# A change to a kernel

A Trainium2 kernel in raw Bass. Each change is traced through the code before it is run; then its result is given, and at the end why.

## The inputs

From the reference program:

~~~python
D_MODEL = 1024
BATCH = 1
SEQ = 256
DEPTH = 2
CTX_LEN = 256
GRID_W = 64
N_MIXERS = 2
N_HEADS = 8
HEAD_DIM = 64
V_DIM = 2 * HEAD_DIM
QK_WIDTH = N_HEADS * 2 * HEAD_DIM
V_WIDTH = N_HEADS * V_DIM
ROPE_THETA = 10000.0
ROPE_PAIRS = HEAD_DIM // 4
N_FOURIER_GROUPS = 4
FOURIER_GROUP = D_MODEL // N_FOURIER_GROUPS
D_FF = 2816
N_MOD = 9
Q_BLOCK = 128
EPS = 1e-6
N_ATTN_LAYERS = (DEPTH + N_MIXERS - 1) // N_MIXERS
N_FOURIER_LAYERS = DEPTH // N_MIXERS
DEPTH_2 = 1
CHUNK = 64
SB_BLOCK = 128
SB_HEADS = 8
SB_HEAD_DIM = 64
SB_WIDTH = SB_HEADS * SB_HEAD_DIM
RET_HEADS = 8
RET_QK_DIM = 64
RET_V_DIM = 128
RET_QK_WIDTH = RET_HEADS * RET_QK_DIM
RET_V_WIDTH = RET_HEADS * RET_V_DIM
IN_COLS = 3 * SB_WIDTH + 2 * RET_QK_WIDTH + 2 * RET_V_WIDTH
N_BRANCHES = 2
ROPE_BASE = 10000.0
N_GROUPS = 4
EXPERTS_PER_GROUP = 4
N_EXPERTS = N_GROUPS * EXPERTS_PER_GROUP
TOP_K_IN_GROUP = 2
D_FF_EXPERT = 512
_drawn_inputs = setup_inputs
def setup_inputs(seed=0):
    out = dict(first_inputs(seed))
    for name, value in second_inputs(seed + 1).items():
        if name != "x":
            out[name + "_2"] = value
    return out
def setup_inputs(seed=0):
    import zlib
    import numpy as np
    out = dict(_drawn_inputs(seed))
    spreads = {}
    factors = {'attn_q_g': 3.68,
     'attn_k_g': 4.026,
     'attn_lam_q1': 3.816,
     'attn_lam_k1': 5.071,
     'attn_lam_q2': 3.929,
     'attn_lam_k2': 8.0,
     'norm_mix_g_2': 2.679,
     'b_gate_2': 6.304,
     'ret_norm_g_2': 5.062,
     'norm_ffn_g_2': 3.184,
     'b_group_router_2': 4.149,
     'b_expert_router_2': 4.061,
     'norm_final_g_2': 2.841}
    for name, (base, spread) in spreads.items():
        noise = np.random.default_rng([zlib.crc32(name.encode()), seed]).standard_normal(out[name].shape)
        drawn = base * np.exp(spread * noise) if base else spread * noise
        out[name] = __import__('jax').numpy.asarray(drawn.astype(out[name].dtype))
    for name, factor in factors.items():
        out[name] = (out[name] * factor).astype(out[name].dtype)
    return out
~~~

## The kernel

This version passes the check below. Parts that the changes do not touch are left out, as marked.

~~~python
from contextlib import ExitStack
import numpy as np
import concourse.bass as bass
from concourse import mybir
F32 = mybir.dt.float32
F32R = mybir.dt.float32r
ALU = mybir.AluOpType
ACT = mybir.ActivationFunctionType
AX_X = mybir.AxisListType.X
P = 128
D = 1024
KD = D // P
SEQ = 256
CTX = 256
BOTH = SEQ + CTX
X_COLS = slice(CTX, BOTH)
D_FF = 2816
N_MOD = 9
# ... lines 19 to 23 left out
MOD_W = 256
MOD_UNITS = N_MOD * D // MOD_W
MOD_NEED = 2 * D // MOD_W
MOD_FIRST = 3 * D // MOD_W
MOD_BOTH = 2 * D // MOD_W
MOD_JOBS = 2 * MOD_UNITS - MOD_FIRST + MOD_BOTH
MOD_HELD = 2 * U
MOD_SHIFT = MOD_HELD // U
# ... lines 32 to 38 stand in the diff
GATE_TURN_AT = {5: (8,), 7: (9,), 10: (10, 11)}
N_EXPERTS = 16
# ... lines 41 to 44 left out
SLOTS = 5 * P
SLOTS_FIRST = 2 * P
# ... lines 47 to 75 left out
NORM_W = BOTH + 4
# ... lines 77 to 93 left out
N_VEC = _at
B_MOD = N_VEC
N_COLS = N_VEC + 2 * N_MOD * KD
# ... lines 97 to 100 left out
        at, n = CONST[name]
# ... lines 102 to 107 left out
    for name, half in (("rot16", 16), ("rot32", 32)):
# ... lines 109 to 114 left out
    before = (i[:, None] < i[None, :]).astype(np.float32)
# ... lines 116 to 185 left out
def build(nc, t, out):
# ... lines 187 to 191 left out
    with ExitStack() as ctx:
        place = [((nc.sbuf_base + 63) // 64) * 64]
        def sb(name, width, dt=F32, parts=P, at=None):
            where = place[0] if at is None else at
            if at is None:
                place[0] += 32 * -(-width // 8)
                assert place[0] <= 229344 - 32, (name, place[0])
            return nc.alloc_sbuf_tensor_at(name, [parts, width], dt, offset=where)
        def sem(name):
            return ctx.enter_context(nc.semaphore(name))
# ... lines 202 to 207 left out
        xs = sb("xs", KD * BOTH)
        nhi_at = place[0]
        nhi = sb("nhi", KD * NORM_W, F32R)
        nlo = sb("nlo", KD * NORM_W, F32R)
        cst = sb("cst", N_CONST)
        cols = sb("cols", N_COLS)
        csil = sb("csil", 16)
        modc = sb("modc", 3 * 72)
        acol = sb("acol", 3 * 24)
# ... lines 217 to 228 left out
        rstd = sb("rstd", BOTH)
        nt = sb("nt", 2 * BOTH)
        sg = sb("sg", 2 * BOTH)
        hf = sb("hf", 2 * BOTH)
        region = place[0]
        hhi = sb("hhi", KD * BOTH, F32R)
        hlo = sb("hlo", KD * BOTH, F32R)
        modw_at = place[0]
# ... lines 237 to 241 left out
        xraw = sb("xraw", 4 * D, at=region + 4 * KD * BOTH)
        MOD_BYTES = 4 * KD * MOD_W
        early_at = [hi_at + MOD_BYTES * m for m in range(4)] + [nhi_at + MOD_BYTES * m for m in range(4)]
# ... lines 245 to 250 stand in the diff
            def __call__(self, name, width, dt=F32, parts=P):
                x = sb(name, width, dt, parts, at=self.at)
# ... lines 253 to 255 left out
        A = At(region)
        QKW = SEQ + BOTH
        qk = A("qk", HEADS * QKW)
        vv = A("vv", 4 * D)
# ... lines 260 to 263 left out
        lamt = A("lamt", 2 * 64)
        lams = A("lams", 8)
# ... lines 266 to 278 left out
        A = At(region)
        A.at = modw_at
# ... lines 281 to 283 left out
        A = At(region)
# ... lines 285 to 298 left out
        A = At(region)
# ... lines 300 to 318 left out
        def bank(b, n=512, first=0, parts=slice(0, P)):
            return ps[parts, 512 * b + first:512 * b + first + n]
# ... lines 321 to 327 left out
        hhi_ready = sem("hhi_ready")
        hlo_ready = sem("hlo_ready")
# ... lines 330 to 335 stand in the diff
        mod_link = sem("mod_link")
        mod_jobs = sem("mod_jobs")
# ... lines 338 to 344 left out
        rstd_ready = sem("rstd_ready")
        nt_ready = sem("nt_ready")
        nhi_ready = sem("nhi_ready")
        nlo_ready = sem("nlo_ready")
        in_x = sem("in_x")
        in_vec = sem("in_vec")
        in_const = sem("in_const")
        vec_turned = sem("vec_turned")
        cols_ready = sem("cols_ready")
# ... lines 354 to 358 left out
        x_rows_turned = sem("x_rows_turned")
        x_turned = sem("x_turned")
# ... lines 361 to 372 left out
        def tn(name, n=0):
            if name not in TINY:
                TINY[name] = (sum(w for _, w in TINY.values()), n)
            at, n = TINY[name]
            assert n and at + n <= 160, name
            return tiny[:, at:at + n]
# ... lines 379 to 410 left out
        def const(name, cols_=None):
            at, n = CONST[name]
            return cst[:, at:at + (n if cols_ is None else cols_)]
# ... lines 414 to 420 left out
        def chunk(x, c, width=None, part=slice(0, BOTH)):
            width = width or (NORM_W if x is nhi or x is nlo else BOTH)
            w = (part.stop if part.stop is not None else width) - (part.start or 0)
            return x[:, bass.ds(c * width + (part.start or 0), w)]
# ... lines 425 to 454 left out
        def shift_of(c, s):
            at = 72 * c + 24 * s
            return modc[:, at:at + KD].unsqueeze(2).to_broadcast([P, KD, SHIFT_COLS])
        S = {}
        def stage_sem(name):
            if name not in S:
                S[name] = sem(name)
# ... lines 462 to 468 stand in the diff
                     "arg_done", "w_exp", "sbo_done", "sb_hi", "sb_lo",
# ... lines 470 to 476 stand in the diff
        def vector_rows():
            pairs = []
            for name, src in (("c", t["c"]), ("c_ctx", t["c_ctx"].rearrange("(a n) -> a n", a=1)),
# ... lines 480 to 482 left out
                n = src.shape[0] * src.shape[1] // P
                pairs.append((vrow[VEC[name]:VEC[name] + n, 0:P], src.rearrange("a (k p) -> (a k) p", p=P)))
            for half in range(2):
                for name, src in (("q_g", t["attn_q_g"]), ("k_g", t["attn_k_g"])):
                    pairs.append((vrow[VEC[name]:VEC[name] + 1, 64 * half:64 * half + 64], src))
# ... lines 488 to 496 left out
        def _(sp):
            def mod_unit(l, m, dst, landed_):
                sp.dma_start(dst.rearrange("p (k n) -> p k n", k=KD), k128(t["w_mod"][l])[:, :, bass.ds(m * MOD_W, MOD_W)]).then_inc(landed_, 16)
            def slab(r, u, nk, src, first=False):
                if not first:
                    sp.wait_ge(lo_ready, U * (r - 1) + u + 1)
                sp.dma_start(raw[:, u * SLOT:u * SLOT + nk * P].rearrange("p (k n) -> p k n", k=nk), src).then_inc(landed[u], 16)
            def cols_of(w, c):
                return k128(w)[:, :, bass.ds(c * P, P)]
            def first_slab(u):
# ... lines 507 to 517 stand in the diff
                first_unit(m)
            for u in range(2, U):
                first_slab(u)
            for m in range(MOD_NEED, MOD_FIRST):
                if m == MOD_FIRST - 1:
                    sp.wait_ge(x_rows_turned, 8)
                first_unit(m)
            sp.dma_start(cst[:, N_CONST_FIRST:], t["consts"][:, N_CONST_FIRST:]).then_inc(in_const, 16)
            sp.dma_start(head_rows[:, :], t["head_rows"]).then_inc(in_const, 16)
            MOD_CUTS = ((0, 1, 2, 3, 4), (0, 3, 4), (0, 3))
            def mod_load(r, u, lowest, jobs=range(MOD_JOBS - MOD_HELD)):
# ... lines 529 to 533 left out
                if job < 2 * MOD_BOTH:
                    q = job // 2
                    if job % 2 == 0:
                        if q >= 2:
                            sp.wait_ge(mod_jobs, 2 * (q - 1))
                        unit(0, MOD_FIRST + q, 2 * (q % 2))
                    return
                slot = (u - MOD_AHEAD) % U
                if job < 2 * MOD_BOTH + U:
                    if slot % 2:
                        sp.wait_ge(mod_first_done, MOD_NEED + 2)
                    else:
                        sp.wait_ge(mod_jobs, 2 * MOD_BOTH - 2 + slot)
                else:
                    sp.wait_ge(mod_jobs, U * r + (u - MOD_AHEAD - U + 1))
# ... lines 549 to 551 left out
            def ffn(name, w_gu, w_d, mods=False):
                at = 0
                for th, size in enumerate(THIRDS):
                    r0, rounds, _ = ph[f"{name}.up{th}"]
# ... lines 556 to 569 left out
                    r0, rounds, _ = ph[f"{name}.down{th}"]
# ... lines 571 to 578 left out
            def plain(name, w, c0, nk=KD, mods=False, after=None):
                r0, rounds, _ = ph[name]
# ... lines 581 to 656 left out
        def _(act):
            link_at = [0]
            def link(ins):
                link_at[0] += 1
                ins.then_inc(act_link, 1)
                act.wait_ge(act_link, link_at[0])
            def split_hi(r, u, nk, wait_done=True):
                act.wait_ge(landed[u], 16 * r + 16)
                if wait_done:
                    act.wait_ge(slab_done, U * (r - 1) + u + 1)
                nc.scalar.activation(hi[:, u * SLOT:u * SLOT + nk * P], raw[:, u * SLOT:u * SLOT + nk * P], ACT.Copy).then_inc(hi_ready, 1)
# ... lines 668 to 703 left out
            def mod_row_copy(m):
                act.wait_ge(mod_rows, m + 1)
                if m >= 2:
                    act.wait_ge(mod_first_done, m - 1)
                nc.scalar.activation(row_buffer(m)[:, 0:2 * MOD_W], bank(5 + m % 2), ACT.Copy).then_inc(mod_rows_copied, 1)
# ... lines 709 to 755 left out
            def square(s, T, k, after):
# ... lines 757 to 762 left out
                nc.scalar.activation(sq[:, (k % 2) * BOTH:(k % 2) * BOTH + T], chunk(xs, k, part=tok(T)), ACT.Square).then_inc(sq_ready, 1)
            def norm_root(s, T):
                act.wait_ge(var_ready, 2 * s + 2)
                nc.scalar.activation(rstd[:, 0:T], rv_[:, 0:T], ACT.Sqrt).then_inc(rstd_ready, 1)
            def norm_hi(s, T, shift, full=None, between=None):
                for k in range(KD):
                    if between:
                        between(k)
                    act.wait_ge(nt_ready, scaled_before(s) + k + 1)
                    src = nt[:, (k % 2) * BOTH:(k % 2) * BOTH + T]
                    if full is not None:
                        nc.scalar.activation(full[:, k * SEQ:(k + 1) * SEQ], src, ACT.Identity, bias=shift(k)[0]).then_inc(S["xf_ready"], 1)
                        if s == FOURIER_NORM:
                            continue
                    halves = list(zip(shift(k), (T - SEQ, 0)))
                    for b, at in halves:
                        ins = nc.scalar.activation(chunk(nhi, k, part=slice(BOTH - T + at, BOTH - T + at + SEQ)), src[:, at:at + SEQ], ACT.Identity, bias=b)
                    ins.then_inc(nhi_ready, 1)
            def norm(s, T, shift, full=None):
                norm_root(s, T)
                norm_hi(s, T, shift, full)
            def mod_shift(sets, s):
                return lambda k: [modc[:, 72 * c + 24 * s + k:72 * c + 24 * s + k + 1] for c in sets]
            def mod_late(s, c, part):
                return s, lambda k: acol[:, 24 * c + 8 * part + k:24 * c + 8 * part + k + 1], (c, part)
            act.dma_start(cst[:, 0:N_CONST_FIRST], t["consts"][:, 0:N_CONST_FIRST]).then_inc(in_const, 16)
            for dst, src in vector_rows():
                act.dma_start(dst, src).then_inc(in_vec, 16)
            act.wait_ge(cols_ready, 1)
            nc.scalar.activation(csil[:, :], cols[:, 0:16], ACT.Silu)
            nc.scalar.activation(csil_rows[:, :].rearrange("p (k n) -> p k n", k=KD)[:, :, 0:2], cols[:, 0:16].rearrange("p (c k) -> p k c", c=2),
# ... lines 794 to 812 stand in the diff
            def qk_square(n):
                h = n % HEADS
# ... lines 815 to 817 left out
                if n < HEADS:
                    src, dst = qk[:, h * QKW + SEQ:(h + 1) * QKW], sq[:, (h % 2) * BOTH:(h % 2 + 1) * BOTH]
                else:
                    src, dst = qk[:, h * QKW:h * QKW + SEQ], sq[:, (h % 2) * BOTH:(h % 2) * BOTH + SEQ]
                nc.scalar.activation(dst, src, ACT.Square).then_inc(S["qk_sq"], 1)
            def qk_root(i):
                x = slice(0, BOTH) if i == 0 else slice(BOTH, QKW)
# ... lines 825 to 828 left out
                    qk_root(0)
                qk_square(HEADS + c)
# ... lines 831 to 838 stand in the diff
                else:
                    act.wait_ge(slab_done, U * ph["v"][0] + 2 * c + 2)
                dst = vv[:, 2 * half * D:2 * (half + 1) * D].rearrange("p (t n) -> p t n", t=2)[:, :, c * 2 * P:(c + 1) * 2 * P]
                nc.scalar.activation(dst, bank(half).rearrange("p (t n) -> p t n", t=2), ACT.Copy).then_inc(evacuated, 1)
            def split_after(c, u):
                split_hi(ph["v"][0] + c // 2 + 1, 2 * (c % 2) + u, KD)
            for half in range(2):
                keep_v(0, half)
            for u in range(2):
                split_after(0, u)
            def exps(n):
                act.wait_ge(S["max_done"], n + 1)
                if n >= 2:
                    act.wait_ge(S["at_done"], n - 1)
                for c in range(2):
                    ti = 2 * (n % 2) + c
                    nc.scalar.activation(ee[:, ti * BOTH:(ti + 1) * BOTH], bank(4 + ti), ACT.Exp, bias=mx[:, ti:ti + 1],
                                         scale=0.125, accum_out=rsum[:, ti:ti + 1]).then_inc(S["exp_done"], 1)
            def turned_copy(n):
                h, q = n // 2, n % 2
                act.wait_ge(S["at_done"], n + 1)
                if h >= 2:
                    act.wait_ge(S["o_done"], h - 1)
                dst = aTs[h % 2][:, :].rearrange("p (k n) -> p k n", k=4)[:, :, q * P:(q + 1) * P]
                nc.scalar.activation(dst, bank(3).rearrange("p (k n) -> p k n", k=4), ACT.Copy).then_inc(S["at_copied"], 1)
            def o_square(h):
                act.wait_ge(S["o_copied"], h + 1)
# ... lines 866 to 869 left out
            def o_hi(h):
                act.wait_ge(S["on_full"], h + 1)
                nc.scalar.activation(chunk(nhi, h, part=slice(0, SEQ)), oT[:, h * SEQ:(h + 1) * SEQ], ACT.Copy).then_inc(S["on_hi"], 1)
# ... lines 873 to 966 left out
            for q in range(4):
                act.wait_ge(S["xt_turned"], q + 1)
                for h in range(2):
                    nc.scalar.activation((hf, sg)[q // 2][:, (2 * q % 4 + h) * SEQ:(2 * q % 4 + h + 1) * SEQ].rearrange("p (k f) -> p k f", k=2), turned_pair(q)[:, :, h], ACT.Square,
                                         accum_out=tn("ss", 8)[:, 2 * q + h:2 * q + h + 1]).then_inc(S["xt_sq"], 1)
                nc.scalar.activation(token_pair(uhi, q), turned_pair(q), ACT.Copy).then_inc(S["xt_hi"], 1)
            act.wait_ge(var_ready, 15)
            nc.scalar.activation(tn("rstd", 2), tn("inv", 2), ACT.Sqrt).then_inc(rstd_ready, 1)
            def gather_hi(k, first):
                act.wait_ge(S["g_ps"], (0 if first else KD) + k + 1)
                src = bank(k, SEQ) if first else bank(4 + k % 4, SLOTS - SLOTS_FIRST)
                at = k * SLOTS + (0 if first else SLOTS_FIRST)
                nc.scalar.activation(xghi[:, at:at + (SLOTS_FIRST if first else SLOTS - SLOTS_FIRST)], src, ACT.Copy,
                                     scale=col("norm_ffn", k)).then_inc(S["g_hi"], 1)
            for k in range(KD):
                gather_hi(k, True)
            act.wait_ge(S["sm_ps"], 1)
            nc.scalar.activation(smat[:, :], ps[:, 0:5 * SEQ], ACT.Copy).then_inc(S["sm_done"], 1)
# ... lines 985 to 989 left out
            def silu(s):
                act.wait_ge(moe_used, up_at(s) + 4)
                for b in blocks_of(s):
                    if s:
                        act.wait_ge(S["m_hidden"], blocks_before(s - 1) + len(blocks_of(s - 1)))
                    else:
                        act.wait_ge(S["ws_ready"], 1)
                    d = side_of(s, b)
                    nc.scalar.activation(sg[:, d * 512:(d + 1) * 512], bank(d), ACT.Silu, scale=wslot[:, 5 * b + 4:5 * b + 5]).then_inc(S["m_silu"], 1)
# ... lines 999 to 1003 left out
            def y_hi(p):
                for b in blocks_of(IN_GROUP * p):
                    act.wait_ge(moe_used, y_done(p))
                    for n in range(2):
                        at = side_of(IN_GROUP * p, b) * D + n * 512
# ... lines 1009 to 1011 left out
            for h in range(2):
                act.wait_ge(S["rt_max"], h + 1)
                nc.scalar.activation(tn("e", 8)[:, 4 * h:4 * h + 4], lg[:, 20 * h:20 * h + 4], ACT.Exp, bias=tn("negm", 2)[:, h:h + 1],
# ... lines 1015 to 1021 stand in the diff
                    i = up_at(s) + c - (UP_SLABS if s == N_EXPERTS else 0)
                    if s == 0 and (c < 5 or c >= UP_SLABS) or s == N_EXPERTS and c < UP_SLABS:
# ... lines 1024 to 1040 left out
            for n in range(2):
                for h in range(2):
                    act.wait_ge(S["x_added"], 6 + 2 * n + h + 1)
                    nc.scalar.activation((hf, sg)[n][:, h * 512:(h + 1) * 512], x_tok[:, h * D + n * 512:h * D + (n + 1) * 512], ACT.Square,
                                         accum_out=tn("ss", 8)[:, 2 * n + h:2 * n + h + 1]).then_inc(S["xt_sq"], 1)
# ... lines 1046 to 1048 left out
            nc.scalar.activation(tn("rstd", 2), tn("inv", 2), ACT.Sqrt).then_inc(rstd_ready, 1)
        @block.vector
        def _(dve):
            link_at = [0]
            def link(ins):
                link_at[0] += 1
                ins.then_inc(dve_link, 1)
                dve.wait_ge(dve_link, link_at[0])
            v = nc.vector
            def split_lo(r, u, nk):
                dve.wait_ge(hi_ready, U * r + u + 1)
                s = slice(u * SLOT, u * SLOT + nk * P)
                v.tensor_tensor(lo[:, s], raw[:, s], hi[:, s].bitcast(F32), ALU.subtract).then_inc(lo_ready, 1)
            def add_square(s, T, k):
                dve.wait_ge(sq_ready, KD * s + k + 1)
                acc, x = sqsum[:, 0:T], sq[:, (k % 2) * BOTH:(k % 2) * BOTH + T]
                if k == 1:
                    if s:
                        dve.wait_ge(sq_summed, s)
                    v.tensor_tensor(acc, sq[:, 0:T], x, ALU.add).then_inc(sq_used, 2)
                else:
                    dve.wait_ge(sq_used, (KD - 1) * s + k)
                    v.tensor_tensor(acc, acc, x, ALU.add).then_inc(sq_used, 1)
# ... lines 1072 to 1106 left out
            def late_split(name):
                r0, rounds, _ = ph[name]
# ... lines 1109 to 1217 left out
            def norm_var(s, T):
                dve.wait_ge(sq_summed, s + 1)
                v.tensor_scalar(rs[:, 0:T], bank(4, T), 1.0 / D, EPS, ALU.mult, ALU.add).then_inc(var_ready, 1)
                dve.wait_ge(var_ready, 2 * s + 1)
                v.reciprocal(rv_[:, 0:T], rs[:, 0:T]).then_inc(var_ready, 1)
            def norm_apply(s, T, gain, shift, split=True):
                dve.wait_ge(rstd_ready, s + 1)
                def lo_of(k):
                    dve.wait_ge(nhi_ready, splits_before(s) + k + 1)
                    for b, at in zip(shift(k), (T - SEQ, 0)):
                        part = slice(BOTH - T + at, BOTH - T + at + SEQ)
                        f = nt[:, (k % 2) * BOTH + at:(k % 2) * BOTH + at + SEQ]
                        ins = v.scalar_tensor_tensor(out=chunk(nlo, k, part=part), in0=f, scalar=b,
                                                     in1=chunk(nhi, k, part=part).bitcast(F32), op0=ALU.add, op1=ALU.subtract)
                    ins.then_inc(nlo_ready, 1)
                for k in range(KD):
                    if k >= 2 and split:
                        dve.wait_ge(nlo_ready, splits_before(s) + k - 1)
                    elif k >= 2:
                        dve.wait_ge(S["xf_ready"], k - 1)
                    for a, at in zip(gain(k), (T - SEQ, 0)):
                        ins = v.scalar_tensor_tensor(out=nt[:, (k % 2) * BOTH + at:(k % 2) * BOTH + at + SEQ],
                                                     in0=chunk(xs, k, part=slice(BOTH - T + at, BOTH - T + at + SEQ)), scalar=a,
                                                     in1=rstd[:, at:at + SEQ], op0=ALU.mult, op1=ALU.mult)
                    ins.then_inc(nt_ready, 1)
                    if k and split:
                        lo_of(k - 1)
                if split:
                    lo_of(KD - 1)
            def mod_late(s, c, part):
                return s, lambda k: acol[:, 24 * c + 8 * part + k:24 * c + 8 * part + k + 1], (c, part)
            def mod_gain(sets, s):
                return lambda k: [acol[:, 24 * c + 8 * s + k:24 * c + 8 * s + k + 1] for c in sets]
            def mod_shift(sets, s):
                return lambda k: [modc[:, 72 * c + 24 * s + k:72 * c + 24 * s + k + 1] for c in sets]
# ... lines 1253 to 1256 left out
            def take_mod(sets, l, b0, b1, last=True):
                for i, (k, cond) in enumerate(sets):
                    ins = v.tensor_tensor(modc[:, 72 * k + b0:72 * k + b1], modps[:, 72 * l + b0:72 * l + b1, cond],
                                          cols[:, B_MOD + 72 * l + b0:B_MOD + 72 * l + b1], ALU.add)
                    if i == len(sets) - 1:
# ... lines 1262 to 1273 stand in the diff
                                         1.0 if s == 1 else 0.5, None, ALU.mult))
            XC = ((0, 0), (1, 1))
# ... lines 1276 to 1299 stand in the diff
                dve.wait_ge(mod_first_done, MOD_FIRST)
                dve.wait_ge(mod_summed, ph["l0f1.down0"][0] * U - MOD_LAG)
                take_mod(XC, 0, 16, 24)
                dve.wait_ge(mod_copied, 2)
                gate_cols(XC, 0)
# ... lines 1305 to 1307 left out
            take_mod(XC, 0, 24, 40)
# ... lines 1309 to 1331 left out
            dve.wait_ge(in_const, 48)
            for i, name in enumerate(("q_g", "k_g")):
                v.tensor_scalar(rotg[:, i * P:(i + 1) * P], const("rot16"), col(name), None, ALU.mult)
            def qk_inverse(i):
                x = slice(0, BOTH) if i == 0 else slice(BOTH, QKW)
                dve.wait_ge(S["qk_summed"], HEADS * (i + 1))
                v.tensor_scalar(tq[0:2 * HEADS, x], bank(5 - i, BOTH if i == 0 else SEQ, parts=slice(0, 2 * HEADS)), 1.0 / 64, EPS, ALU.mult, ALU.add).then_inc(S["qk_var"], 1)
                dve.wait_ge(S["qk_var"], 2 * i + 1)
                v.reciprocal(tr[0:2 * HEADS, x], tq[0:2 * HEADS, x]).then_inc(S["qk_var"], 1)
            def qk_rope(h):
# ... lines 1342 to 1350 left out
                link(v.scalar_tensor_tensor(out=nt[:, 768:1024], in0=kx, scalar=col("k_g"), in1=const("cosA"), op0=ALU.mult, op1=ALU.mult))
                qx = qk[:, h * QKW:(h + 1) * QKW].rearrange("p (a n) -> p a n", a=3)[:, 0:3:2]
                v.tensor_tensor(qx, nt[:, 0:512].rearrange("p (a n) -> p a n", a=2), nt[:, 512:1024].rearrange("p (a n) -> p a n", a=2), ALU.add).then_inc(S["qk_roped"], 1)
# ... lines 1354 to 1359 left out
            qk_inverse(1)
            qk_rope(HEADS - 1)
# ... lines 1362 to 1368 stand in the diff
                kx = qk[:, h * QKW + 2 * SEQ:(h + 1) * QKW]
                b = 2 + 4 * (h % 2)
# ... lines 1371 to 1376 left out
                split_lo(ph["v"][0] + c // 2 + 1, 2 * (c % 2) + u, KD)
            for h in range(HEADS):
# ... lines 1379 to 1385 stand in the diff
            def rows_max(n):
                dve.wait_ge(S["s_done"], n + 1)
# ... lines 1388 to 1390 left out
                link(v.reduce_max(unit_cols(gqk4, n), ps[:, 512 * b:512 * (b + 2)].rearrange("p (c n) -> p c n", c=2), AX_X))
                v.tensor_scalar(unit_cols(mx, n), unit_cols(gqk4, n), -0.125, None, ALU.mult).then_inc(S["max_done"], 1)
            def weights(n):
# ... lines 1394 to 1400 left out
                v.scalar_tensor_tensor(out=e0, in0=e1, scalar=rsum2[:, 2 * q + 1:2 * q + 2], in1=e0, op0=ALU.mult, op1=ALU.add).then_inc(S["a_done"], 1)
            def o_copy(h):
                dve.wait_ge(S["o_done"], h + 1)
                v.tensor_copy(oT[:, h * SEQ:(h + 1) * SEQ], bank(value_bank(h), SEQ)).then_inc(S["o_copied"], 1)
            def o_inverse(i):
# ... lines 1406 to 1408 left out
                v.tensor_scalar(tq[0:HEADS, x], sums, 1.0 / P, EPS, ALU.mult, ALU.add).then_inc(S["on_var"], 1)
# ... lines 1410 to 1415 left out
            def o_lo(h):
                dve.wait_ge(S["on_hi"], h + 1)
                v.tensor_tensor(chunk(nlo, h, part=slice(0, SEQ)), oT[:, h * SEQ:(h + 1) * SEQ], chunk(nhi, h, part=slice(0, SEQ)).bitcast(F32), ALU.subtract).then_inc(S["on_lo"], 1)
# ... lines 1419 to 1616 left out
            dve.wait_ge(rstd_ready, 8)
            for h in range(2):
                link(v.scalar_tensor_tensor(out=l3[:, h], in0=bank(6 + h, 20), scalar=tn("rstd", 2)[:, h:h + 1], in1=rbias[:, :], op0=ALU.mult, op1=ALU.add))
            best(l3[:, :, 0:4], "group", "gmax").then_inc(S["rt_onehot"], 1)
            v.tensor_scalar(tn("negm", 2), tn("gmax", 2), -1.0, None, ALU.mult).then_inc(S["rt_max"], 2)
# ... lines 1622 to 1633 left out
            v.tensor_tensor(order[:, 1:4], tn("late", 3), slot_row("three"), ALU.add).then_inc(S["rt_order"], 1)
# ... lines 1635 to 1639 left out
            def place_tokens(a, b):
                for h in range(2):
                    v.tensor_scalar(pmat[:, h * SLOTS + a:h * SLOTS + b], slot_row("iota")[:, a:b], tn("slot", 2)[:, h:h + 1], None,
                                    ALU.is_equal).then_inc(S["rt_place"], 1)
            place_tokens(0, SLOTS_FIRST)
            place_tokens(SLOTS_FIRST, SLOTS)
            def gather_lo(k, first):
                dve.wait_ge(S["g_hi"], (0 if first else KD) + k + 1)
                src = bank(k, SEQ) if first else bank(4 + k % 4, SLOTS - SLOTS_FIRST)
                at = k * SLOTS + (0 if first else SLOTS_FIRST)
                at = slice(at, at + (SLOTS_FIRST if first else SLOTS - SLOTS_FIRST))
                v.scalar_tensor_tensor(out=xglo[:, at], in0=src, scalar=col("norm_ffn", k), in1=xghi[:, at].bitcast(F32),
                                       op0=ALU.mult, op1=ALU.subtract).then_inc(S["g_lo"], 1)
            for k in range(KD):
                gather_lo(k, True)
            def moe_split_lo(i):
                dve.wait_ge(moe_hi, i + 1)
                v.tensor_tensor(ring(False, i), raw_slab(i), ring(True, i).bitcast(F32), ALU.subtract).then_inc(moe_lo, 1)
            for i in range(2):
                moe_split_lo(i)
            spread = tn("spread", 32).rearrange("p (h j g) -> p h j g", h=2, j=4)
            link(v.tensor_tensor(spread, l3[:, :, 4:20].rearrange("p h (g j) -> p h j g", g=4), tn2("group", 4).unsqueeze(2).to_broadcast([P, 2, 4, 4]), ALU.mult))
            link(v.reduce_sum(tn2("in", 4), spread, AX_X))
# ... lines 1663 to 1674 stand in the diff
            link(v.tensor_tensor(tn2("one", 4), tn2("one", 4), tn2("g1", 1).to_broadcast([P, 2, 4]), ALU.mult))
            link(v.tensor_tensor(tn2("two", 4), tn2("two", 4), tn2("g2", 1).to_broadcast([P, 2, 4]), ALU.mult))
            v.tensor_copy(w5[:, :, 4:5], tn2("rstd", 1))
            v.tensor_tensor(w5[:, :, 0:4], tn2("one", 4), tn2("two", 4), ALU.add).then_inc(S["rt_weights"], 1)
            def slot_weights():
                w = wslot[:, :].rearrange("p (b n) -> p b n", n=5)
                dve.wait_ge(S["ws_ps"], 1)
                link(v.tensor_copy(w, bank(7, 25).rearrange("p (b n) -> p b n", n=5)))
                v.tensor_tensor(w[:, :, 0:4], w[:, :, 0:4], w[:, :, 4:5].to_broadcast([P, 5, 4]), ALU.mult).then_inc(S["ws_ready"], 1)
# ... lines 1684 to 1693 left out
            def hidden_lo(s):
                for n, b in enumerate(blocks_of(s)):
                    dve.wait_ge(S["mh_hi_done"], blocks_before(s) + n + 1)
                    at = hidden_at(s, b)
                    v.tensor_tensor(mh_lo[:, at:at + 512], bank(side_of(s, b)), mh_hi[:, at:at + 512].bitcast(F32), ALU.subtract).then_inc(S["mh_lo_done"], 1)
            def y_lo(p):
                for b in blocks_of(IN_GROUP * p):
                    for n in range(2):
                        at = side_of(IN_GROUP * p, b) * D + n * 512
                        dve.wait_ge(S["yo_hi"], 2 * b + n + 1)
                        v.tensor_tensor(ulo[:, at:at + 512], bank(y_bank(b) + n), uhi[:, at:at + 512].bitcast(F32), ALU.subtract).then_inc(S["yo_lo"], 1)
            def x_add(p, h):
                dve.wait_ge(S["sc_done"], 2 * p + h + 1)
                x = x_tok[:, h * D:(h + 1) * D]
                v.tensor_tensor(x, x, ps[:, 2 * 512:4 * 512], ALU.add).then_inc(S["x_added"], 1)
# ... lines 1709 to 1740 left out
                v.scalar_tensor_tensor(out=out_t[:, h * D:(h + 1) * D], in0=x_tok[:, h * D:(h + 1) * D], scalar=tn("rstd", 2)[:, h:h + 1],
                                       in1=gfin[:, :], op0=ALU.mult, op1=ALU.mult).then_inc(S["fin_out"], 1)
        @block.tensor
        def _(pe):
# ... lines 1745 to 1772 left out
            def rows_pairs(name, T, side=None):
                r0, rounds, _ = ph[name]
# ... lines 1775 to 1896 left out
            def norm_sum(s, T):
                pe.wait_ge(sq_used, (KD - 1) * (s + 1))
                pe.matmul(bank(4, T), const("ones"), sqsum[:, 0:T], start=True, stop=False)
                pe.wait_ge(sq_ready, KD * (s + 1))
                last = (KD - 1) % 2 * BOTH
                pe.matmul(bank(4, T), const("ones"), sq[:, last:last + T], start=False, stop=True).then_inc(sq_summed, 1)
            def normed(s):
                return lambda k: pe.wait_ge(nlo_ready, splits_before(s) + k + 1)
            def late(s):
                def chunk_ready(k):
                    if k == 4:
# ... lines 1908 to 1935 stand in the diff
            mod_first_turn(MOD_NEED - 1)
            ffn("l0f1", BOTH, 0, mods=True, squares=(1, BOTH))
# ... lines 1938 to 1940 left out
            def qk_sum(n):
                h = n % HEADS
                pe.wait_ge(S["qk_sq"], n + 1)
                w = const("half_sums")[:, 2 * HEADS * h:2 * HEADS * (h + 1)]
                if n < HEADS:
                    o, x = bank(5, parts=slice(0, 2 * HEADS)), sq[:, (h % 2) * BOTH:(h % 2 + 1) * BOTH]
# ... lines 1947 to 1959 left out
            pe.wait_ge(in_const, 48)
# ... lines 1961 to 2388 left out
~~~

## The check

Each version is built for the chip and then run in the instruction-level simulator with its race detector on. The run must end, and the outputs must be finite and agree with the reference within bounds. A version can fail by a data race, a semaphore race, a deadlock, NaN or inf, wrong values, a read of memory that it has not written, or a refusal by the build. The simulator fills memory that was never written with NaN and refuses most reads of bytes that still belong to an earlier tile. The race detector takes semaphore waits and drains, with what follows from them, as order. Queue order serves between TensorE's matmuls and transposes, except in the row-tile case below; on another engine it does not order a compute instruction's write after an earlier compute instruction's read, whatever the distance. It also counts as data races, when nothing orders them, two engines on one PSUM bank and 32-partition quadrant, reads included; two matmuls from different row tiles of one tiling mode into one bank and quadrant; and two Pool instructions in which different Q7 cores both read or both write the same 16 partitions, the cores being counted from each operand's start partition. A wait on an engine's compute instruction covers its earlier compute instructions. Most reads of SBUF or PSUM bytes last written under another tensor's name are refused, padding included.

## Change 1, to the kernel above

~~~diff
--- before.py
+++ after.py
@@ -32,7 +32,7 @@
 MOD_SCALED = 6
 MOD_AHEAD = 5
 MOD_LAG = 3
-MOD_EARLY = 4
+MOD_EARLY = 6
 ROW_TILES = 4
 GATE_ROWS_AT = {3: 8, 4: 9, 6: 10, 7: 11}
 GATE_COPY_AT = {1: (8,), 2: (9,), 3: (10, 11)}
@@ -245,6 +245,7 @@
         early_at += [modw_at + MOD_BYTES, modw_at + 3 * MOD_BYTES, region + MOD_BYTES, region + 4 * KD * BOTH + MOD_BYTES]
         mod_early = [sb(f"mod_early{m}", KD * MOD_W, at=early_at[m]) for m in range(MOD_FIRST)]
         vrow = sb("vrow", 3 * P, at=region)
+        x_rstd = [sb(f"x_rstd{i}", 4 * BOTH, at=at) for i, at in enumerate((region, modw_at))]
         class At:
             def __init__(self, start):
                 self.at = start
@@ -330,6 +331,7 @@
         mod_landed = [sem(f"mod_landed{s}") for s in range(U)]
         slot_landed = [sem(f"slot_landed{m}") for m in range(MOD_FIRST)]
         mod_first_done = sem("mod_first_done")
+        first_gain = sem("first_gain")
         mod_rows = sem("mod_rows")
         mod_rows_copied = sem("mod_rows_copied")
         mod_scaled = sem("mod_scaled")
@@ -462,7 +464,7 @@
             return S[name]
         for name in ("in_lam", "v_done", "qk_summed", "in_dft", "in_dec0", "in_dec1", "in_router", "router_scaled",
                      "qk_sq", "qk_rot", "qk_roped", "qk_ss", "qk_var", "qk_rstd", "qk_done", "s_done", "max_done", "exp_done",
-                     "a_done", "at_done", "at_copied", "o_done", "o_copied", "lam_sum", "lam_exp",
+                     "a_done", "at_done", "at_copied", "o_done", "o_copied", "lam",
                      "on_sq", "on_ss", "on_spread", "on_var", "on_rstd", "on_full", "on_hi", "on_lo",
                      "xf_ready", "y_done", "y_copied", "f_done", "f_hi", "f_lo",
                      "rot_ps", "rot_done", "z_done", "sp_done", "lk_done", "suf_done",
@@ -470,7 +472,7 @@
                      "rs_done", "rw_done", "ro_done", "ro_spread", "ro_sq", "ro_ss", "ro_var", "ro_rstd", "ro_full", "ro_hi", "ro_lo",
                      "gate_raw", "gate_done", "mix_full", "mix_hi", "mix_lo",
                      "xt_turned", "xt_sq", "xt_hi", "xt_lo", "rt_ps", "rt_max", "rt_onehot", "rt_counts",
-                     "rt_order", "rt_place", "rt_exp", "rt_e2in", "rt_e2", "rt_weights", "ws_ps", "ws_ready", "sm_ps", "sm_done",
+                     "rt_order", "rt_place", "rt_exp", "rt_e2", "rt_weights", "ws_ps", "ws_ready", "sm_ps", "sm_done",
                      "g_ps", "g_hi", "g_lo", "m_silu", "m_hidden", "m_turned", "mh_hi_done", "mh_lo_done",
                      "yo_hi", "yo_lo", "sc_done", "x_added", "fin_out"):
             stage_sem(name)
@@ -507,11 +509,11 @@
                 slab(0, u, KD, cols_of(t["ffn1_w_gu"][0], u // 2 + (D_FF // P if u % 2 else 0)), first=True)
             def first_unit(m):
                 mod_unit(0, m, mod_early[m][:, :], slot_landed[m])
-            for m in range(MOD_EARLY):
-                first_unit(m)
             for i, src in enumerate((t["ctx"], t["x"])):
                 for h in range(2):
                     sp.dma_start(xraw[:, (2 * i + h) * D:(2 * i + h + 1) * D], src[0, h * P:(h + 1) * P, :]).then_inc(in_x, 16)
+            for m in range(MOD_EARLY):
+                first_unit(m)
             for u in range(2):
                 first_slab(u)
             for m in range(MOD_EARLY, MOD_NEED):
@@ -794,19 +796,31 @@
                                  ACT.Silu).then_inc(csil_ready, 1)
             act.wait_ge(eps_ready, 1)
             nc.scalar.activation(rootc[:, :], epsc[:, :], ACT.Sqrt)
-            for m in range(MOD_EARLY):
-                mod_row_copy(m)
             act.wait_ge(x_turned, 8)
             for k in range(KD):
                 square(0, BOTH, k, 0)
-            mod_row_copy(MOD_EARLY)
-            act.wait_ge(mod_first_done, MOD_EARLY)
+                if k in (2, 4, 6):
+                    mod_row_copy(k // 2 - 1)
+            mod_row_copy(3)
+            mod_row_copy(4)
+            norm_root(0, BOTH)
+            mod_row_copy(5)
             for u in range(2):
                 split_hi(0, u, KD, wait_done=False)
-                mod_row_copy(MOD_EARLY + 1 + u)
-            norm_root(0, BOTH)
-            mod_row_copy(MOD_NEED - 1)
-            norm_hi(0, BOTH, mod_shift((0, 1), 0), between=lambda k: split_hi(0, 2, KD, wait_done=False) if k == 5 else None)
+            mod_row_copy(6)
+            mod_row_copy(7)
+            def first_hi(k):
+                if k == 0:
+                    act.wait_ge(first_gain, 1)
+                src = x_rstd[k // 4][:, k % 4 * BOTH:(k % 4 + 1) * BOTH]
+                for c in range(2):
+                    ins = nc.scalar.activation(chunk(nhi, k, part=slice(c * SEQ, (c + 1) * SEQ)), src[:, c * SEQ:(c + 1) * SEQ], ACT.Identity,
+                                               bias=modc[:, 72 * c + k:72 * c + k + 1], scale=acol[:, 24 * c + k:24 * c + k + 1])
+                ins.then_inc(nhi_ready, 1)
+            for k in range(KD):
+                first_hi(k)
+                if k == 4:
+                    split_hi(0, 2, KD, wait_done=False)
             split_hi(0, 3, KD, wait_done=False)
             ffn("l0f1", BOTH, squares=(1, BOTH), mods=True)
             norm(1, BOTH, mod_shift((0, 1), 1))
@@ -831,8 +845,8 @@
             plain("k", mods=MOD_SHIFT, side=qk_square)
             plain("q", side=q_side)
             qk_root(1)
-            act.wait_ge(S["lam_sum"], 1)
-            nc.scalar.activation(lams[:, 2:4], lams[:, 0:2], ACT.Exp).then_inc(S["lam_exp"], 1)
+            act.wait_ge(S["lam"], 1)
+            nc.scalar.activation(lams[:, 2:4], lams[:, 0:2], ACT.Exp).then_inc(S["lam"], 1)
             def keep_v(c, half):
                 if half == 0:
                     act.wait_ge(S["v_done"], c + 1)
@@ -1015,7 +1029,7 @@
                                      accum_out=tn("sum", 2)[:, h:h + 1]).then_inc(S["rt_exp"], 1)
             for i in range(2, 5):
                 moe_split_hi(i)
-            act.wait_ge(S["rt_e2in"], 1)
+            act.wait_ge(S["rt_e2"], 1)
             nc.scalar.activation(tn("e2", 2), tn("d", 2), ACT.Exp).then_inc(S["rt_e2"], 1)
             for s in range(N_EXPERTS + 1):
                 for c in range(STEP_SLABS):
@@ -1262,12 +1276,17 @@
                         ins.then_inc(mod_copied, 1)
                     else:
                         link(ins)
-            def gain_cols(sets, l, s):
-                for k, _ in sets:
-                    link(v.scalar_tensor_tensor(out=acol[:, 24 * k + 8 * s:24 * k + 8 * s + 8],
+            def gain_cols(sets, l, s, signal=None):
+                for i, (k, _) in enumerate(sets):
+                    ins = (v.scalar_tensor_tensor(out=acol[:, 24 * k + 8 * s:24 * k + 8 * s + 8],
                                                 in0=modc[:, 72 * k + 24 * s + 8:72 * k + 24 * s + 16], scalar=1.0,
                                                 in1=cols[:, VEC["norm_g"] + 24 * l + 8 * s:VEC["norm_g"] + 24 * l + 8 * s + 8],
                                                 op0=ALU.add, op1=ALU.mult))
+                    if signal is not None and i == len(sets) - 1:
+                        ins.then_inc(signal, 1)
+                        dve.wait_ge(signal, 1)
+                    else:
+                        link(ins)
             def gate_cols(sets, s):
                 for k, _ in sets:
                     link(v.tensor_scalar(gcol[:, 24 * k + 8 * s:24 * k + 8 * s + 8], modc[:, 72 * k + 24 * s + 16:72 * k + 24 * s + 24],
@@ -1276,24 +1295,45 @@
             v.memset(csil_rows[:, :], 0.0)
             link(v.memset(zcol[:, :], 0.0))
             v.memset(epsc[:, :], EPS).then_inc(eps_ready, 1)
-            dve.wait_ge(vec_turned, 1)
-            v.tensor_copy(cols[:, :], bank(6, N_COLS)).then_inc(cols_ready, 1)
             for i in range(8):
                 dve.wait_ge(x_rows_turned, i + 1)
                 half, tc = i % 2, i // 2
                 dst = xs[:, :].rearrange("p (k n) -> p k n", k=KD)[:, 4 * half:4 * half + 4, tc * P:(tc + 1) * P]
                 v.tensor_copy(dst, bank(i % 4).rearrange("p (k n) -> p k n", k=4)).then_inc(x_turned, 1)
+            dve.wait_ge(vec_turned, 1)
+            v.tensor_copy(cols[:, :], bank(6, N_COLS)).then_inc(cols_ready, 1)
             for k in range(1, KD - 1):
                 add_square(0, BOTH, k)
             norm_var(0, BOTH)
+            dve.wait_ge(rstd_ready, 1)
+            for k in range(KD):
+                v.tensor_tensor(x_rstd[k // 4][:, k % 4 * BOTH:(k % 4 + 1) * BOTH], chunk(xs, k), rstd[:, :], ALU.mult)
             for u in range(2):
                 split_lo(0, u, KD)
             dve.wait_ge(mod_first_done, MOD_NEED)
             dve.wait_ge(cols_ready, 1)
             take_mod(XC, 0, 0, 16)
             dve.wait_ge(mod_copied, 1)
-            gain_cols(XC, 0, 0)
-            norm_apply(0, BOTH, mod_gain((0, 1), 0), mod_shift((0, 1), 0))
+            gain_cols(XC, 0, 0, first_gain)
+            def first_scale(k):
+                src = x_rstd[k // 4][:, k % 4 * BOTH:(k % 4 + 1) * BOTH]
+                for c in range(2):
+                    f = src[:, c * SEQ:(c + 1) * SEQ]
+                    ins = v.tensor_scalar(nt[:, (k % 2) * BOTH + c * SEQ:(k % 2) * BOTH + (c + 1) * SEQ], f, acol[:, 24 * c + k:24 * c + k + 1],
+                                          modc[:, 72 * c + k:72 * c + k + 1], ALU.mult, ALU.add)
+                ins.then_inc(nt_ready, 1)
+            def first_lo(k):
+                dve.wait_ge(nhi_ready, k + 1)
+                dve.wait_ge(nt_ready, k + 1)
+                v.tensor_tensor(chunk(nlo, k, part=slice(0, BOTH)), nt[:, (k % 2) * BOTH:(k % 2 + 1) * BOTH],
+                                chunk(nhi, k, part=slice(0, BOTH)).bitcast(F32), ALU.subtract).then_inc(nlo_ready, 1)
+            for k in range(KD):
+                if k >= 2:
+                    dve.wait_ge(nlo_ready, k - 1)
+                first_scale(k)
+                if k:
+                    first_lo(k - 1)
+            first_lo(KD - 1)
             for u in range(2, U):
                 split_lo(0, u, KD)
             def first_gates():
@@ -1362,7 +1402,7 @@
             dve.wait_ge(S["in_lam"], 80)
             lam2 = lamv[:, :].rearrange("p (a b n) -> p a b n", a=2, b=2)
             link(v.tensor_tensor(lamt[:, :].rearrange("p (a n) -> p a n", a=2), lam2[:, :, 0, :], lam2[:, :, 1, :], ALU.mult))
-            v.reduce_sum(lams[:, 0:2], lamt[:, :].rearrange("p (a n) -> p a n", a=2), AX_X).then_inc(S["lam_sum"], 1)
+            v.reduce_sum(lams[:, 0:2], lamt[:, :].rearrange("p (a n) -> p a n", a=2), AX_X).then_inc(S["lam"], 1)
             def qk_head(h):
                 q_ = qk[:, h * QKW:h * QKW + SEQ]
                 kc = qk[:, h * QKW + SEQ:h * QKW + 2 * SEQ]
@@ -1379,7 +1419,7 @@
                 qk_head(h)
             for u in range(2):
                 split_after(0, u)
-            dve.wait_ge(S["lam_exp"], 1)
+            dve.wait_ge(S["lam"], 2)
             link(v.tensor_tensor(lams[:, 4:5], lams[:, 3:4], lams[:, 2:3], ALU.subtract))
             link(v.tensor_scalar(lams[:, 5:6], lams[:, 4:5], -LAM_INIT, None, ALU.add))
             link(v.tensor_scalar(gqk[:, 0:1], col("sub_g"), 1.0 - LAM_INIT, None, ALU.mult))
@@ -1663,12 +1703,12 @@
             link(best(tn2("in", 4), "one", "v1"))
             link(v.scalar_tensor_tensor(out=tn2("in", 4), in0=tn2("one", 4), scalar=-BIG, in1=tn2("in", 4), op0=ALU.mult, op1=ALU.add))
             link(best(tn2("in", 4), "two", "v2"))
-            v.tensor_tensor(tn("d", 2), tn("v2", 2), tn("v1", 2), ALU.subtract).then_inc(S["rt_e2in"], 1)
+            v.tensor_tensor(tn("d", 2), tn("v2", 2), tn("v1", 2), ALU.subtract).then_inc(S["rt_e2"], 1)
             for i in range(2, 5):
                 moe_split_lo(i)
             w5 = tn2("w5", 5)
             dve.wait_ge(S["rt_exp"], 2)
-            dve.wait_ge(S["rt_e2"], 1)
+            dve.wait_ge(S["rt_e2"], 2)
             link(v.scalar_tensor_tensor(out=tn("den", 2), in0=tn("e2", 2), scalar=1.0, in1=tn("sum", 2), op0=ALU.add, op1=ALU.mult))
             link(v.reciprocal(tn("g1", 2), tn("den", 2)))
             link(v.tensor_tensor(tn("g2", 2), tn("g1", 2), tn("e2", 2), ALU.mult))
@@ -1908,28 +1948,25 @@
                         norm_sum(s, SEQ)
                     pe.wait_ge(nlo_ready, splits_before(s) + k + 1)
                 return chunk_ready
+            pe.wait_ge(in_const, 16)
+            pe.wait_ge(in_x, 64)
+            for i in range(8):
+                half, tc = i % 2, i // 2
+                if i >= 4:
+                    pe.wait_ge(x_turned, i - 3)
+                for k in range(4):
+                    at = tc * D + (4 * half + k) * P
+                    ins = pe.transpose(bank(i % 4, P, k * P), xraw[:, at:at + P], const("ident"))
+                ins.then_inc(x_rows_turned, 1)
             pe.wait_ge(in_vec, 16 * N_VEC_DMAS)
-            pe.wait_ge(in_const, 16)
             pe.transpose(bank(6, N_VEC), vrow[0:N_VEC, 0:P], const("ident")[0:N_VEC, 0:N_VEC])
             for l in range(2):
                 ins = pe.transpose(bank(6, 72, N_VEC + 72 * l), vrow[0:72, (1 + l) * P:(2 + l) * P], const("ident")[0:72, 0:72])
             ins.then_inc(vec_turned, 1)
             pe.wait_ge(csil_ready, 1)
-            def x_turn():
-                pe.wait_ge(in_x, 64)
-                for i in range(8):
-                    half, tc = i % 2, i // 2
-                    if i >= 4:
-                        pe.wait_ge(x_turned, i - 3)
-                    for k in range(4):
-                        at = tc * D + (4 * half + k) * P
-                        ins = pe.transpose(bank(i % 4, P, k * P), xraw[:, at:at + P], const("ident"))
-                    ins.then_inc(x_rows_turned, 1)
             mod_first_rows(0)
             for m in range(1, MOD_NEED):
-                if m == MOD_EARLY:
-                    x_turn()
-                if m == MOD_EARLY + 2:
+                if m == 4:
                     norm_sum(0, BOTH)
                 mod_first_rows(m)
                 mod_first_turn(m - 1)
~~~

### Trace

1. The diff in order.
- `MOD_EARLY` goes from 4 to 6.
- `x_rstd[0]` and `x_rstd[1]` are new, 4*BOTH fp32 each, at `region` and `modw_at`.
- `first_gain` is a new semaphore. `lam_sum`/`lam_exp` merge into `lam`, and `rt_e2in`/`rt_e2` into `rt_e2`.
- SP: the x/ctx loads go ahead of the early units, of which there are now six.
- ACT: row copies interleave with squares, `norm_root` moves earlier, and `first_hi` reads `x_rstd` with scale and bias.
- ACT/DVE: the lam and rt_e2 waits are renumbered.
- DVE: `gain_cols` takes a signal, x turns precede the `cols` copy, `x_rstd` is formed early, and `first_scale`/`first_lo` replace `norm_apply`.
- PE: x transposes come first and `norm_sum(0)` sits at m == 4.

2. Merged semaphores. `lam`: DVE's `reduce_sum` brings it to 1, ACT waits 1 and its Exp brings it to 2, DVE waits 2. ACT increments only after its own wait passed, so value 1 can come from DVE alone. `rt_e2` has the same shape: 1 from the subtract, 2 from Exp. Both counts have one source per step.

3. Start-up order. PE waits for 64 on `in_x` and transposes into banks 0-3; from i = 4 it waits `x_turned >= i-3`, which DVE now supplies before it waits on `vec_turned`. PE then transposes vectors into bank 6, DVE copies them, and ACT gives csil. `mod_first_rows(1)` can reach bank 6 only after `csil_ready`, which follows `cols_ready`. No cycle appears.

4. ACT against PE. Row copies 0, 1, 2 follow squares k = 2, 4, 6. PE reaches m = 4 after rows 0-3 and turns 0-2, which need at most copies 0-2. `norm_sum(0)` then needs `sq_ready` 8 and `sq_used` 7; ACT's remaining square 7 does not wait on PE's row 4. Copies 3 and 4 follow, `norm_root` needs `norm_var`, and copies 5, 6, 7 come later. `x_rows_turned` 8, needed for unit 11, arrives early. No hang is visible.

5. The removed `act.wait_ge(mod_first_done, MOD_EARLY)` guarded `hi`, where early units lie. Does `split_hi(0, 0)` now overwrite a unit still being read? `mod_row_copy(5)` stands just before it, and for m = 5 it runs `act.wait_ge(mod_first_done, m - 1)`, that is 4. The same value is waited for.

6. Early units 4-7 lie in `nhi`. `first_hi` writes `nhi` after `first_gain`, which follows `dve.wait_ge(mod_first_done, MOD_NEED)` with MOD_NEED = 8. Those units are finished.

7. `x_rstd` bytes. MOD_BYTES = 4*8*256 = 8192, and each `x_rstd` is 4*512*4 = 8192. `hhi` and `hlo` take 16384 each, so `modw_at` = region + 32768. `x_rstd[0]` is region..+8192: it covers `vrow` (already transposed, since DVE waited `vec_turned`) and stops at early unit 10 at region + 8192. `xraw` occupies region+16384..+32768 and ends where `x_rstd[1]` starts. `x_rstd[1]` is modw_at..+8192 and stops at early unit 8 at modw_at + 8192. Early units do not overlap it.

8. What else uses modw_at..+8192? Early units 8 and 9 sit at offsets MOD_BYTES and 3*MOD_BYTES, the odd slots of the streamed modulation buffer; `if slot % 2: sp.wait_ge(mod_first_done, MOD_NEED + 2)` protects just those. Slot 0 is therefore the 8192 bytes from `modw_at`, exactly `x_rstd[1]`. Its first load is job 0 in `mod_load`: q = 0, job % 2 == 0, and `if q >= 2` does not hold, so `unit(0, MOD_FIRST + q, 2 * (q % 2))` goes to slot 0 with no printed wait.

9. When is job 0 issued? The wait `U * r + (u - MOD_AHEAD - U + 1)` is job - U + 1, so job = U*r + u - 5. With U = 4 (`slot_landed`/`split` loops use u 0-3, MOD_HELD // U = MOD_SHIFT), job 0 belongs to r = 1, u = 1. The slab there waits `lo_ready >= U*0 + 1 + 1` = 2; slab (1, 0) waits for 1. These are the values after `split_lo(0, 1)`. Lines 529 to 533 and the ffn loop are left out.

10. Where does `lo_ready` = 2 stand against the uses of `x_rstd[1]`? DVE order: write `x_rstd` for k = 0..7, `split_lo(0, 0)`, `split_lo(0, 1)`, wait `mod_first_done` 8, `take_mod`, `gain_cols`, then `first_scale(k)`. The writes precede `lo_ready` 2, so those are ordered. The reads are not: `first_scale(4..7)` on DVE and `first_hi(4..7)` on ACT take `x_rstd[1]` after `first_gain`, well after `lo_ready` 2. SP can issue the slot 0 DMA after `lo_ready` 2, and nothing printed holds it until those reads finish. The third slabs, `split_lo(0, 2)` and (0, 3), come after `first_lo`, but a load needing `lo_ready` 3 is slab (1, 2), behind job 0 in SP order.

11. Could the earlier SP queue order help? Units 8-11 go ahead of it, and unit 11 waits only for `x_rows_turned` 8, which is early. The Trainium skill's DMA page says DMAs on one queue are not ordered by completion, and that a semaphore wait is the order there is. So the write has no edge after the ACT and DVE reads. Before this change slot 0 had no earlier occupant, so the lack of a wait cost nothing.

12. The remaining new accesses. DVE's reads of its own `x_rstd` follow its waits on `mod_copied` and `first_gain`, set by later DVE instructions. `first_lo` waits `nhi_ready` and `nt_ready`; `first_scale(k)` reuses an `nt` half after `nlo_ready >= k-1`. ACT's scale and bias are `[128,1]` SBUF operands, which an ACTIVATE accepts. `x_rstd[0]` in `hhi` is next overwritten by the hidden halves, which depend on `nlo`.

13. Weighing. The one fault is the slot 0 modulation DMA over `x_rstd[1]` before ACT and DVE have read it. Were the data to land first, the reads would take weights under another name, but the missing order exists on every schedule. The residual doubt is the left-out head of `mod_load`. The forecast is a data race.

Verdict before the run: it fails with a data race (chance of passing: 13 in 100).

### Result

The version failed with a data race.

~~~text
RaceCondition: Single-core race (core 0)
READ(x_rstd1_95) without proper synchronization with prior op WRITE(modw_76) that updates mod_landed0 to 16, but this READ only waited on mod_landed0 >= 0. The prior op is SDMA packets on HWDGE queue of SP (qSPDynamicHW) engines 0,1,2,3,4,5,6,7,8,9,10,11,12,13,14,15 (#24 on engine 0).
Prior Instruction I-177 :  SP DMACopy out=[dt.float32@modw_76_set:[[8192, 128], [256, 8], [1, 256]]] in=[dt.float32@in_w_mod_set+3072:[[9216, 128], [1179648, 8], [1, 256]]] queue=qSPDynamicHW mode=Copy oob_is_err=True cce_op=AluOpType.bypass single_packet=False ant_dge_precooked=True  update:S[mod_landed0]+=16
Current Instruction I-2197 : ACT Activation out=[dt.float32r@nhi_53_set+2064:[[4128, 128], [1, 256]]] in=[dt.float32@x_rstd1_95_set:[[2048, 128], [1, 256]], dt.float32@modc_58_set+4:[[216, 128], [1, 1]], dt.float32@acol_59_set+4:[[72, 128], [1, 1]], 0] func=ActivationFunctionType.Identity 
~~~

## Trying a fix

Steps 8 to 10 found it: I-177 is job 0, whose source offset 3072 is MOD_FIRST * MOD_W, writing slot 0 of `modw`. I-2197 is `first_hi(4)`: offset 2064 is 4 * NORM_W and `x_rstd1` is its input. The load must wait until both engines have read `x_rstd[1]`; `nlo_ready` 8 proves that.

~~~diff
--- before.py
+++ after.py
@@ -537,4 +537,6 @@
                     q = job // 2
                     if job % 2 == 0:
+                        if q == 0:
+                            sp.wait_ge(nlo_ready, KD)
                         if q >= 2:
                             sp.wait_ge(mod_jobs, 2 * (q - 1))
~~~

The eighth `nlo_ready` comes from `first_lo(7)`, after every `first_scale` on DVE and after its wait for `nhi_ready` 8, so it covers both engines' reads of `x_rstd[1]`. Nothing up to it needs a load behind job 0: the early units and the four round 0 slabs are already queued, so no cycle appears. Later increments of `nlo_ready` follow the counted ones. What remains is a second fault hidden behind this one. Chance of passing: 85 in 100.

The patched version gave wrong values.

~~~text
output 0 (1, 256, 1024): relative error 4.609e-01 (under 2e-2 is asked for); farthest at (0, 125, 16): 8.539956092834473 for -0.9805377721786499
~~~

### A second try, on top of the first

The race is gone, and wrong values that it hid now show: output 0 differs by 4.609e-01. Context takes columns 0 to 255 and x takes 256 to 511, as `X_COLS` and the load order of `t["ctx"], t["x"]` say. The vectors come as "c", then "c_ctx", so set 0 modulates x. The removed calls passed sets (0, 1) to `norm_hi` and `norm_apply`, whose `zip(shift(k), (T - SEQ, 0))` puts set 0 at column 256 and set 1 at column 0. The change's `first_hi` and `first_scale` put set c at `c * SEQ`, which exchanges the two. The first message showed it already: `nhi` offset 2064, chunk 4's column 0, was written with `modc` offset 4, set 0. High and low halves agree on the exchange, so both functions need set c at its old columns.

~~~diff
--- before.py
+++ after.py
@@ -816,6 +816,6 @@
                     act.wait_ge(first_gain, 1)
                 src = x_rstd[k // 4][:, k % 4 * BOTH:(k % 4 + 1) * BOTH]
-                for c in range(2):
-                    ins = nc.scalar.activation(chunk(nhi, k, part=slice(c * SEQ, (c + 1) * SEQ)), src[:, c * SEQ:(c + 1) * SEQ], ACT.Identity,
+                for c, at in enumerate((SEQ, 0)):
+                    ins = nc.scalar.activation(chunk(nhi, k, part=slice(at, at + SEQ)), src[:, at:at + SEQ], ACT.Identity,
                                                bias=modc[:, 72 * c + k:72 * c + k + 1], scale=acol[:, 24 * c + k:24 * c + k + 1])
                 ins.then_inc(nhi_ready, 1)
@@ -1320,7 +1320,7 @@
             def first_scale(k):
                 src = x_rstd[k // 4][:, k % 4 * BOTH:(k % 4 + 1) * BOTH]
-                for c in range(2):
-                    f = src[:, c * SEQ:(c + 1) * SEQ]
-                    ins = v.tensor_scalar(nt[:, (k % 2) * BOTH + c * SEQ:(k % 2) * BOTH + (c + 1) * SEQ], f, acol[:, 24 * c + k:24 * c + k + 1],
+                for c, at in enumerate((SEQ, 0)):
+                    f = src[:, at:at + SEQ]
+                    ins = v.tensor_scalar(nt[:, (k % 2) * BOTH + at:(k % 2) * BOTH + at + SEQ], f, acol[:, 24 * c + k:24 * c + k + 1],
                                           modc[:, 72 * c + k:72 * c + k + 1], ALU.mult, ALU.add)
                 ins.then_inc(nt_ready, 1)
~~~

With `at` running over SEQ and 0, set 0 again scales and shifts the x columns and set 1 the context columns, in the high half and in the low half alike. The same two pieces of each chunk are written, and the increment still stands on the second, so counts, space and order stay as they ran without a race. What could remain is a further numeric fault under this one, but the rest of the arithmetic equals the removed code's. Chance of passing: 95 in 100.

The patched version passed the check.

The first run bears out the wait: the race is gone. The second confirms the columns: `at` over SEQ and 0 brings the values within bounds; neither function's edit was run alone. Both faults are cured without a chip run. The wait gives up the overlap of job 0 with the first norm. Slab (1, 2), which step 10 puts behind it, already waited for `lo_ready` 3, which follows `first_lo(7)`; whether another load is held rests on left-out lines. Without over-waiting, waits for `nt_ready` 8 and `nhi_ready` 8 would spare `first_lo(7)`. "equals the removed code's" is loose in rounding: the gain now multiplies after `rstd`.

## Why change 1 failed

The rule comes from the message and the code: a DMA that reuses bytes must be ordered, by semaphore waits or drains or what follows from them, after the last read on every engine that reads them. In the passing kernel no early unit or other printed early tensor lay in slot 0, so its first load needed none.

A chip could be harmed: the Trainium skill's architecture page calls unsynchronized access to one memory a real hazard, and weights could replace the scaled x.

The second fault's rule is that a gain and a shift must meet the tokens of their own set. The old `zip` kept the pairing, and no wait can restore it.

The trace in hindsight. The forecast was right. Steps 8 to 10 decided it. Step 13 is false in "The one fault is the slot 0 modulation DMA": there were two. The exchanged halves gave finite wrong values once the race was cured, and the patched version does not have them.

Step 6 is false in "Early units 4-7 lie in `nhi`": `nhi` takes 4\*8\*516 = 16512 bytes, so only units 4 and 5 and the first 128 bytes of unit 6 lie there, and the rest of 6 and all of 7 lie in `nlo`. Its conclusion stands, since `first_lo` writes `nlo` after the same wait for MOD_NEED.

Step 5 places early units in `hi`, but the width of `hi` is left out, so which of them lie there is not shown; the wait for 4 covers units 0-3 wherever they lie.

Step 9's U = 4 and its job formula are inferred with lines 529 to 533 left out; `slot_landed`, which it cites for U, has MOD_FIRST = 12 entries and does not show it. Step 12's words on later writes of `hhi` also rest on unseen lines. The result settles the doubt about an unseen wait in `mod_load`.

To carry over. When a new tensor is laid over a streaming buffer, find the first load into each slot it covers, since that load may have no wait, and order it after the last read on every engine. When a helper is replaced by a hand-written loop, compare which half each index took.
